# A change to a kernel

A Trainium2 kernel in Tile. Each change is traced through the code before it is run; then its result is given, and at the end why.

## The inputs

From the reference program:

~~~python
D_MODEL = 1024
BATCH = 1
SEQ = 256
DEPTH = 1
N_MEM = 256
EPS = 1e-6
MLSTM_HEADS = 4
MLSTM_HEAD_DIM = D_MODEL // MLSTM_HEADS
MLSTM_DIM = MLSTM_HEADS * MLSTM_HEAD_DIM
MLSTM_CHUNK = 128
CONV_WIDTH = 4
SGU_GROUPS = 8
SGU_GROUP_DIM = D_MODEL // SGU_GROUPS
SGU_DIM = SGU_GROUPS * SGU_GROUP_DIM
SGU_CHUNK = 128
N_BRANCH = 2
IN_WIDTHS = (2 * MLSTM_DIM, MLSTM_DIM, MLSTM_DIM, MLSTM_HEADS, MLSTM_HEADS, SGU_DIM, SGU_DIM, N_BRANCH * D_MODEL)
IN_DIM = sum(IN_WIDTHS)
SPLIT_POINTS = tuple(int(s) for s in np.cumsum(IN_WIDTHS)[:-1])
XATTN_HEADS = 4
XATTN_HEAD_DIM = D_MODEL // XATTN_HEADS
XATTN_DIM = XATTN_HEADS * XATTN_HEAD_DIM
MOE_GROUPS = 4
EXPERTS_PER_GROUP = 8
N_EXPERTS = MOE_GROUPS * EXPERTS_PER_GROUP
MOE_TOPK = 2
EXPERT_FF = D_MODEL // 2
MOE_BLOCK = 128
GRID_W = 64
CTX_LEN = 256
D_HYENA = 512
HYENA_ORDER = 2
FILTER_EMB = 33
FILTER_WIDTH = 64
FILTER_TARGET = 1e-2
FAST_DECAY_PCT = 0.3
SLOW_DECAY_PCT = 1.5
N_HEADS = 4
HEAD_DIM = 64
def setup_inputs(seed=0):
    out = dict(first_inputs(seed))
    for name, value in second_inputs(seed + 1).items():
        if name != "x":
            out[name + "_2"] = value
    return out
def setup_inputs(seed=0):
    import zlib
    import numpy as np
    out = dict(_drawn_inputs(seed))
    spreads = {}
    factors = {'norm_mix_g': 3.42,
     'b_gate': 8.0,
     'conv_b': 48.899,
     'mh_norm_g': 4.691,
     'sgu_norm_g': 5.064,
     'b_s': 4.104,
     'norm_x_g': 7.07,
     'norm_mem_g': 8.0,
     'b_rg': 64.0,
     'b_re': 37.744,
     'norm_f_g': 8.532,
     'b_ada_2': 3.325,
     'g_mix_post_2': 34.407,
     'g_ffn_pre_2': 2.725,
     'g_ffn_post_2': 36.074,
     'hy_conv_b_2': 28.69,
     'hy_f_b1_2': 18.183,
     'hy_f_b2_2': 19.125,
     'hy_f_b3_2': 4.639,
     'hy_f_freq_2': 25.343,
     'lambda_q1_2': 3.177,
     'lambda_k1_2': 170.824,
     'att_subln_g_2': 39.624,
     'norm_moe_g': 8.0,
     'w_rg': 3.051,
     'w_re': 3.004,
     'w1': 2.82,
     'g_mix_pre_2': 2.772,
     'hy_f_w1_2': 3.161,
     'hy_f_w2_2': 2.89,
     'hy_f_w3_2': 3.025,
     'lambda_q2_2': 8.0,
     'lambda_k2_2': 64.0}
    for name, (base, spread) in spreads.items():
        noise = np.random.default_rng([zlib.crc32(name.encode()), seed]).standard_normal(out[name].shape)
        drawn = base * np.exp(spread * noise) if base else spread * noise
        out[name] = __import__('jax').numpy.asarray(drawn.astype(out[name].dtype))
    for name, factor in factors.items():
        out[name] = (out[name] * factor).astype(out[name].dtype)
    return out
~~~

## The kernel

This version passes the check below. Parts that the changes do not touch are left out, as marked.

~~~python
import math
from contextlib import ExitStack
import numpy as np
import concourse.bass as bass
import concourse.tile as tile
from concourse import mybir
F32 = mybir.dt.float32
F32R = mybir.dt.float32r
BF16 = mybir.dt.bfloat16
I32 = mybir.dt.int32
AF = mybir.ActivationFunctionType
OP = mybir.AluOpType
AX = mybir.AxisListType
PSUM = bass.MemoryType.PSUM
P = 128
D = 1024
# ... lines 17 to 25 left out
WIDE = ("x", "mem", "w_in", "w_out", "w_xq", "w_xkv", "w_xo", "w1", "w3", "w2", "mh_norm_g", "sgu_norm_g", "b_gate", "b_if",
# ... lines 27 to 30 left out
def layout(inp):
# ... lines 32 to 36 left out
    g["l_wif"] = blocks(a["w_in"][0][:, 4096:4104])
    g["l_wr"] = blocks(np.concatenate([a["w_rg"][0], a["w_re"][0]], 1))
    g["l_br"] = np.concatenate([a["b_rg"][0], a["b_re"][0]])[None]
    g["l_wsT"] = a["w_s"][0].transpose(2, 0, 1)
# ... lines 41 to 79 left out
def body(nc, tc, I, out, dbg=None):
    with ExitStack() as ctx:
        _body(nc, tc, I, out, ctx, dbg or {})
def _body(nc, tc, I, out, ctx, dbg):
    V, A, G, T = nc.vector, nc.scalar, nc.gpsimd, nc.tensor
# ... lines 85 to 87 left out
    wk = ctx.enter_context(tc.tile_pool(name="wk", bufs=1))
    ps = ctx.enter_context(tc.tile_pool(name="ps", bufs=1, space=PSUM))
    def pool(name, side=None):
        kw = {"side": side} if side else {}
        return tc.tile_pool(name=name, bufs=1, reuse_waits="tile", **kw)
# ... lines 93 to 123 left out
    def wloads(wsrc, c0, n, KB=8):
        return [wload(wsrc[kb * P:(kb + min(4, KB - kb)) * P, c0:c0 + n], min(4, KB - kb), n) for kb in range(0, KB, 4)]
    def bcast(pl, src, n, off=0, eng=None, name=None, **kw):
        t = pl.tile([P, n], F32, name=name or "bc", **kw)
        (eng or nc.gpsimd).dma_start(t, bass.AP(tensor=src.tensor, offset=src.offset + off, ap=[[0, P], [1, n]]))
        return t
# ... lines 130 to 135 left out
    G.memset(nhalf, -0.5)
    w_in = I["w_in"][0]
    w_qk0 = [wtile(4, 512), wtile(4, 512)]
    def w_qk(k):
        return w_qk0[k // 4][:, k % 4:k % 4 + 2, :], w_in[k * P:(k + 2) * P, 0:512].rearrange("(k p) n -> p k n", p=P)
# ... lines 141 to 145 left out
    A.activation(wk.tile([P, 8], F32, name="warm", tag="rs8", bufs=4), nhalf, AF.Copy)
# ... lines 147 to 152 left out
    x = cst.tile([P, 2, D], F32, name="x")
# ... lines 154 to 159 left out
    bif = bcast(cst, I["b_if"], 8, name="bif")
    after, pend, last = [], [], {}
    def rsq(ss, k, mul, name="rs", pl=None):
# ... lines 163 to 166 left out
        G.tensor_scalar(r, ss, mul, EPS, op0=OP.mult, op1=OP.add)
        last["pool"] = G.tensor_tensor(r, r, nhalf[:, :k], op=OP.pow)
        return r
    def junk():
        return wk.tile([P, D], BF16, name="junk", tag="junk", bufs=1)
# ... lines 172 to 176 left out
    def hilo(hi, lo, src, sc=1.0):
        A.activation(hi, src, AF.Copy, scale=sc)
        V.scalar_tensor_tensor(lo, src, sc, f(hi), op0=OP.mult, op1=OP.subtract)
    def lo_of(lo, hi, src, g_, b):
        tb = wk.tile([P, S], F32, name="tb", tag="tb", bufs=1)[:, :lo.shape[1]]
        V.tensor_scalar(tb, src, g_, b, op0=OP.mult, op1=OP.add)
        V.tensor_tensor(lo, tb, f(hi), op=OP.subtract)
    def rows_of(dst, gcol):
        for hf in range(2):
            p = smp("rbc")
            for k in range(4):
                T.matmul(p[:, k * P:(k + 1) * P], gcol[:, 4 * hf + k:4 * hf + k + 1].to_broadcast([P, P]), ident,
# ... lines 189 to 196 left out
    def tr_split(src, KB, gcol=None, sc=1.0, bcol=None, hl=None, name="t", g="A"):
        hi, lo = hl if hl else (xTt(name + "h", g), xTt(name + "l", g))
        for kk in range(0, KB, 2):
# ... lines 200 to 203 left out
            for j in range(2):
# ... lines 205 to 207 left out
                else:
                    last["hi"] = A.activation(hi[:, k, :], pv[:, j, :], AF.Identity, bias=bcol[:, k:k + 1], scale=gcol[:, k:k + 1])
                    lo_of(lo[:, k, :], hi[:, k, :], pv[:, j, :], gcol[:, k:k + 1], bcol[:, k:k + 1])
        return hi, lo
    def split(w, n, place=None):
# ... lines 213 to 217 left out
        with tc.issue_after(last["sq"].ins) if "sq" in last else ExitStack():
            last["act"] = A.activation(h[:, :n], w, AF.Copy)
        last["dve"] = V.tensor_tensor(l[:, :n], w, f(h[:, :n]), op=OP.subtract)
        return h, l
    def dense(xh, xl, KB, ws, n, consume, ahead=None, tail=0):
        accs = [acc(), acc()]
        def products(k, t, h, l):
            s = slice(t * P, (t + 1) * P)
            p = accs[t][:, :n]
            T.matmul(p, xh[:, k, s], h[:, :n], start=k == 0, stop=False)
            T.matmul(p, xh[:, k, s], l[:, :n], start=False, stop=False)
            T.matmul(p, xl[:, k, s], h[:, :n], start=False, stop=k == KB - 1)
        held = []
        for k in range(KB):
            if ahead:
                ahead(k)
            held.append((k, split(ws[k // 4][:, k % 4, :], n)))
            if pend:
                pend.pop(0)()
            if k < KB - tail:
                for t in range(2):
                    products(k, t, *held[-1][1])
                held.pop()
            if k % 4 == 3 and after:
                after.pop(0)()
        for t in range(2):
            for k, hl in held:
                products(k, t, *hl)
            consume(t, accs[t][:, :n])
    def dense_T(xh, xl, KB, ws, n, consume, ahead=None):
        nb = n // P
        accs = [acc().rearrange("p (b s) -> p b s", b=2) for _ in range(0, nb, 2)]
        for k in range(KB):
            if ahead:
                ahead(k)
            h, l = split(ws[k // 4][:, k % 4, :], n)
            if pend:
                pend.pop(0)()
            for b in range(nb):
                s = slice(b * P, (b + 1) * P)
                p = accs[b // 2][:, b % 2, :]
                T.matmul(p, h[:, s], xh[:, k, :], start=k == 0 and b % 2 == 0, stop=False)
                T.matmul(p, h[:, s], xl[:, k, :], start=False, stop=False)
                T.matmul(p, l[:, s], xh[:, k, :], start=False, stop=k == KB - 1 and b in (nb - 1, b // 2 * 2 + 1))
            if k % 4 == 3 and after:
                after.pop(0)()
        for i, p in enumerate(accs):
            consume(i, p[:, :min(2, nb - 2 * i), :])
    def dense_tm(xh, xl, chunks, places, done=None):
        sp, i_ = [], 0
        for ws, n, _ in chunks:
            sp.append([])
            for k in range(8):
                sp[-1].append(split(ws[k // 4][:, k % 4, :], n, places[i_]))
                i_ += 1
        for t in range(2):
            s = slice(t * P, (t + 1) * P)
            for (ws, n, consume), hl in zip(chunks, sp):
                p = acc()[:, :n]
                for k, (h, l) in enumerate(hl):
                    T.matmul(p, xh[:, k, s], h[:, :n], start=k == 0, stop=False)
                    T.matmul(p, xh[:, k, s], l[:, :n], start=False, stop=False)
                    T.matmul(p, xl[:, k, s], h[:, :n], start=False, stop=k == 7)
                    if k % 4 == 3 and after:
                        after.pop(0)()
# ... lines 283 to 286 left out
        def place():
            return [pl.tile([P, 512], F32R, name=nm, tag=nm, bufs=bufs) for nm in ("sh", "sl")]
        return [place] * n
    def tr_t(src, t, hi, lo, gcol, bcol):
        s = slice(t * P, (t + 1) * P)
        for kk in (0, 4):
            p = tpp()
            for j in range(4):
                T.transpose(p[:, j * P:(j + 1) * P], src[:, (kk + j) * P:(kk + j + 1) * P], ident)
            for j in range(4):
                k = kk + j
                pj = p[:, j * P:(j + 1) * P]
                A.activation(hi[:, k, s], pj, AF.Identity, bias=bcol[:, k:k + 1], scale=gcol[:, k:k + 1])
                lo_of(lo[:, k, s], hi[:, k, s], pj, gcol[:, k:k + 1], bcol[:, k:k + 1])
    def copy_to(dst, **kw):
        def c(t, p):
            A.activation(dst[:, t, :], p, AF.Copy, **{k: v[:, t:t + 1] for k, v in kw.items()})
        return c
    mx = mixctx.enter_context(pool("mx"))
    def big(name, shape=(P, 2, D)):
        return mx.tile(list(shape), F32, name=name, tag="big", bufs=6)
    xh, xl = xTt("xmh", "A"), xTt("xml", "A")
    def x_hilo(k):
        hilo(xh[:, k, :], xl[:, k, :], xT0[:, k, :], col["norm_mix_g"][:, k:k + 1])
    for k in range(2):
        x_hilo(k)
    cbm = mx.tile([P, I["c_b"].shape[1]], F32, name="cbm")
    nc.sync.dma_start(cbm, I["c_b"])
    triu, maskT, maskN, sel127, nident = (cbm[:, k * P:(k + 1) * P] for k in range(5))
    rx = rsq(sumsq(x), 2, 1.0 / D, name="rx", pl=mx)
    rxh = mx.tile([P, 2], F32, name="rxh")
    V.tensor_scalar(rxh, rx, 0.5, None, op0=OP.mult)
    adac = cst.tile([P, 48, 2], F32, name="adac")
    mods = cst.tile([P, 7, 8], F32, name="mods")
    bada = col["b_ada_2"]
    def cond(pl, names):
        t = pl.tile([P, len(names), D], F32, name="cb")
        for i_, nm in enumerate(names):
            nc.gpsimd.dma_start(t[:, i_, :], bass.AP(tensor=I[nm].tensor, offset=I[nm].offset, ap=[[0, P], [1, D]]))
        return t
    def ada_steps(cb, n0, n1, k, tile_, ahead):
        w = {}
        ns = list(range(n0, n1, k))
        def load(i_):
            if i_ < len(ns):
                w[i_] = tile_()
                nc.gpsimd.dma_start(w[i_], I["l_waT"][ns[i_] * P:(ns[i_] + k) * P, :].rearrange("(k p) n -> p k n", p=P))
        def first():
            with tc.issue_after(last["act"].ins):
                A.activation(cb, cb, AF.Silu)
            with tc.issue_after(last["pool"].ins):
                for i_ in range(ahead):
                    load(i_)
        def step(i_):
            for b in range(k):
                n = ns[i_] + b
                for r_ in range(cb.shape[1]):
                    with tc.issue_after(last["dve"].ins):
                        V.scalar_tensor_tensor(junk(), w[i_][:, b, :], 1.0, cb[:, r_, :], op0=OP.mult, op1=OP.mult,
                                               accum_out=adac[:, n, r_:r_ + 1])
            load(i_ + ahead)
        return [first] + [lambda i_=i_: step(i_) for i_ in range(len(ns))]
    def make_mods():
        for r_ in range(2):
            V.tensor_tensor(adac[:, 0:16, r_], adac[:, 0:16, r_], bada[:, 0:16], op=OP.add)
            V.scalar_tensor_tensor(mods[:, r_, :], adac[:, 8:16, r_], 1.0, col["g_mix_pre_2"], op0=OP.add, op1=OP.mult)
            V.tensor_copy(mods[:, 5 + r_, :], adac[:, 0:8, r_])
    def make_mods2():
        V.tensor_tensor(adac[:, 16:40, 0], adac[:, 16:40, 0], bada[:, 16:40], op=OP.add)
        V.scalar_tensor_tensor(mods[:, 2, :], adac[:, 32:40, 0], 1.0, col["g_ffn_pre_2"], op0=OP.add, op1=OP.mult)
        V.tensor_tensor(mods[:, 3, :], adac[:, 16:24, 0], col["g_mix_post_2"], op=OP.mult)
    def make_mods3():
        V.tensor_tensor(adac[:, 40:48, 0], adac[:, 40:48, 0], bada[:, 40:48], op=OP.add)
        V.tensor_tensor(mods[:, 4, :], adac[:, 40:48, 0], col["g_ffn_post_2"], op=OP.mult)
    def none():
        pass
    with tc.issue_after(last["pool"].ins):
        cb = cond(mx, ("c_2", "c_ctx_2"))
    steps = ada_steps(cb, 0, 16, 1, lambda: wk.tile([P, 1, D], F32, name="waT", tag="xTB", bufs=2), 2)
    ada = [steps[0]] + [none] * 2
# ... lines 367 to 372 stand in the diff
        p = smp("row")
        for t in range(2):
            T.matmul(p[:, t * P:(t + 1) * P], src[:, t:t + 1].to_broadcast([P, P]), ident, start=True, stop=True)
        V.tensor_copy(dst, p[:, :S])
    def qk_chunk(ch):
        def c_qk(i_, p):
            if (ch, i_) == (0, 0):
                row_of(rxr, rx)
            qn = mx.tile([P, 2, S], F32, name="qn", tag="qn", bufs=2)
            def first():
                V.tensor_tensor(qn, p, rxr[:, None, :].to_broadcast([P, 2, S]), op=OP.mult)
            def conv(j):
                blk = ch * 4 + 2 * i_ + j
                pv = qn[:, j, :]
                y = mx.tile([P, S], F32, name="cy", tag="cy", bufs=3)
                A.activation(y, pv, AF.Identity, bias=cbc[:, blk:blk + 1], scale=cwc[:, 48 + blk:49 + blk])
                for tap_ in (2, 1, 0):
                    sh = 3 - tap_
                    V.scalar_tensor_tensor(y[:, sh:], pv[:, :S - sh], cwc[:, 16 * tap_ + blk:16 * tap_ + blk + 1],
                                           y[:, sh:], op0=OP.mult, op1=OP.add)
                A.activation((qT if blk < 8 else kT)[:, blk % 8, :], y, AF.Silu)
# ... lines 394 to 399 stand in the diff
    V.tensor_tensor(whl[:, :, 8:16], wif, f(whl[:, :, 0:8]), op=OP.subtract)
    def gate_logits():
        pz = smp("pz")
        for k in range(8):
            T.matmul(pz[0:16, :S], whl[:, k, :], xh[:, k, :], start=k == 0, stop=False)
            T.matmul(pz[0:8, :S], whl[:, k, 0:8], xl[:, k, :], start=False, stop=k == 7)
        zT = mx.tile([16, S], F32, name="zT")
        V.tensor_copy(zT, pz[0:16, :S])
        p = tpp()
        for t in range(2):
            T.transpose(p[:, 16 * t:16 * t + 16], zT[:, t * P:(t + 1) * P], ident[0:16, 0:16])
        pv = p[:, 0:32].rearrange("p (t n) -> p t n", t=2)
        zl = mx.tile([P, 2, 8], F32, name="zl")
        V.tensor_copy(zl, pv[:, :, 8:16])
        V.tensor_tensor(z, pv[:, :, 0:8], zl, op=OP.add)
        for t in range(2):
            V.scalar_tensor_tensor(z[:, t, :], z[:, t, :], rx[:, t:t + 1], bif, op0=OP.mult, op1=OP.add)
# ... lines 417 to 422 stand in the diff
    A.activation(sp, sp, AF.Exp, scale=-1.0)
    A.activation(sp, sp, AF.Ln, bias=1.0)
    lf = mx.tile([P, 2, 4], F32, name="lf")
    V.scalar_tensor_tensor(lf, zf, 0.0, sp, op0=OP.min, op1=OP.subtract)
    pb = smp("pb")
    T.matmul(pb[:, :8], triu, lf.rearrange("p c h -> p (c h)"), start=True, stop=True)
    b_ = mx.tile([P, 2, 4], F32, name="b_")
    V.tensor_copy(b_.rearrange("p c h -> p (c h)"), pb[:, :8])
    a_ = mx.tile([P, 2, 4], F32, name="a_")
    V.tensor_tensor(a_, zi, b_, op=OP.subtract)
    cm = mx.tile([P, 2, 4], F32, name="cm")
    for c in range(2):
        pa = smp("pa")
        for h in range(4):
            T.matmul(pa[:, h * P:(h + 1) * P], a_[:, c, h:h + 1].to_broadcast([P, P]), ident, start=True, stop=True)
        am = mx.tile([P, 4, P], F32, name="am", tag="am", bufs=1)
        V.tensor_tensor(am, pa.rearrange("p (h s) -> p h s", h=4), maskN[:, None, :].to_broadcast([P, 4, P]), op=OP.add)
        V.tensor_reduce(cm[:, c, :], am, AX.X, OP.max)
    M_ = mx.tile([P, 2, 4], F32, name="M_")
    mt = mx.tile([P, 2, 4], F32, name="mt")
    V.tensor_scalar(M_[:, 0, :], cm[:, 0, :], 0.0, None, op0=OP.max)
    V.tensor_tensor(mt[:, 0, :], b_[:, 0, :], M_[:, 0, :], op=OP.add)
    pl_ = smp("pl")
    T.matmul(pl_[:, 0:4], sel127, M_[:, 0, :], start=True, stop=True)
    T.matmul(pl_[:, 4:8], sel127, mt[:, 0, :], start=True, stop=True)
    ml = mx.tile([P, 2, 4], F32, name="ml")
    V.tensor_copy(ml.rearrange("p c h -> p (c h)"), pl_[:, :8])
    V.tensor_tensor(M_[:, 1, :], cm[:, 1, :], ml[:, 1, :], op=OP.max)
    V.tensor_tensor(mt[:, 1, :], b_[:, 1, :], M_[:, 1, :], op=OP.add)
    ex = mx.tile([P, 2, 4], F32, name="ex")
    V.tensor_tensor(ex[:, 0, :], a_[:, 0, :], ml[:, 0, :], op=OP.subtract)
    V.tensor_tensor(ex[:, 1, :], ml[:, 1, :], M_[:, 1, :], op=OP.subtract)
    A.activation(ex, ex, AF.Exp)
    em = mx.tile([P, 2, 4], F32, name="em")
    A.activation(em, mt, AF.Exp, scale=-1.0)
    ws, iw = ex[:, 0, :], ex[:, 1, :]
    DT = []
    for c in range(2):
        pm = smp("pm")
        for h in range(4):
            T.matmul(pm[:, h * P:(h + 1) * P], M_[:, c, h:h + 1].to_broadcast([P, P]), nident, start=True, stop=True)
        dt = mx.tile([P, 4, P], F32, name="dt%d" % c)
        V.tensor_tensor(dt, pm.rearrange("p (h s) -> p h s", h=4), maskT[:, None, :].to_broadcast([P, 4, P]), op=OP.add)
        for h in range(4):
            A.activation(dt[:, h, :], dt[:, h, :], AF.Exp, bias=a_[:, c, h:h + 1])
        DT.append(dt)
    qk_chunk(1)
    wsT = mx.tile([P, 8, P], F32, name="wsT")
    with tc.issue_after(last["pool"].ins):
        mhg = bcast(mx, I["mh_norm_g"], D, tag="gbc", bufs=2)
# ... lines 473 to 488 stand in the diff
        psd = smp("psd")
        s = slice(c * P, (c + 1) * P)
        for h in range(4):
            for db in range(2):
                T.matmul(psd[:, h * P:(h + 1) * P], kT[:, 2 * h + db, s], qT[:, 2 * h + db, s], start=db == 0, stop=db == 1)
        sd = mx.tile([P, 4, P], F32, name="sd%d" % c)
        V.scalar_tensor_tensor(sd, psd.rearrange("p (h s) -> p h s", h=4), 1.0 / 16, DT[c], op0=OP.mult, op1=OP.mult)
        SD.append(sd)
    for h in range(4):
        pk = tpp()
        for db in range(2):
            T.transpose(pk[:, db * P:(db + 1) * P], kT[:, 2 * h + db, 0:P], ident)
        kw = mx.tile([P, 256], F32, name="kw", tag="kw", bufs=2)
        V.tensor_scalar(kw, pk[:, :256], ws[:, h:h + 1], 1.0 / 16, op0=OP.mult, op1=OP.mult)
        C = mx.tile([P, 2, 257], F32, name="C", tag="C", bufs=2)
        for db in range(2):
            pc = smp("pc")
            T.matmul(pc[:, :257], kw[:, db * P:(db + 1) * P], vv[:, 0, h, :], start=True, stop=True)
            A.activation(C[:, db, :], pc[:, :257], AF.Copy)
        pn = smp("pn0")
        T.matmul(pn[:, :257], SD[0][:, h, :], vv[:, 0, h, :], start=True, stop=True)
        A.activation(num[:, 0, h, :], pn[:, :257], AF.Copy)
        pi = smp("pi")
        for db in range(2):
            T.matmul(pi[:, :257], qT[:, 2 * h + db, P:S], C[:, db, :], start=db == 0, stop=db == 1)
        it = mx.tile([P, 257], F32, name="it", tag="it", bufs=1)
        A.activation(it, pi[:, :257], AF.Copy, scale=iw[:, h:h + 1])
        pn = smp("pn1")
        T.matmul(pn[:, :257], SD[1][:, h, :], vv[:, 1, h, :], start=True, stop=True)
        V.tensor_tensor(num[:, 1, h, :], pn[:, :257], it, op=OP.add)
    dd = mx.tile([P, 8], F32, name="dd")
    den = num[:, :, :, 256:257].rearrange("p c h o -> p (c h o)")
    V.scalar_tensor_tensor(dd, den, -1.0, den, op0=OP.mult, op1=OP.max)
    V.tensor_tensor(dd, dd, em.rearrange("p c h -> p (c h)"), op=OP.max)
    V.reciprocal(dd, dd)
    hs = mx.tile([P, 8], F32, name="hs")
    for c in range(2):
        for h in range(4):
            q = 4 * c + h
            A.activation(junk()[:, :256], num[:, c, h, :256], AF.Square, scale=dd[:, q:q + 1], accum_out=hs[:, q:q + 1])
    r2 = rsq(hs, 8, 1.0 / 256)
    V.tensor_tensor(r2, r2, dd, op=OP.mult)
    vn, uu = big("vn"), big("uu")
    for base, dst in ((5128, vn), (4104, uu)):
        for ch in range(2):
            def c_g(t, p, ch=ch, dst=dst):
                A.activation(dst[:, t, ch * 512:(ch + 1) * 512], p, AF.Gelu_apprx_tanh, scale=rx[:, t:t + 1])
            dense(xh, xl, 8, wloads(w_in, base + ch * 512, 512), 512, c_g)
        if dst is vn:
            r = rsq(sumsq(vn), 2, 1.0 / D)
            for t in range(2):
                V.scalar_tensor_tensor(vn[:, t, :], vn[:, t, :], r[:, t:t + 1], sgg, op0=OP.mult, op1=OP.mult)
            ya = big("ya")
            for c in range(2):
                for h in range(4):
                    q = 4 * c + h
                    V.scalar_tensor_tensor(ya[:, c, h * 256:(h + 1) * 256], num[:, c, h, :256], r2[:, q:q + 1],
                                           mhg[:, h * 256:(h + 1) * 256], op0=OP.mult, op1=OP.mult)
    for g in range(8):
        p = smp("pmix")
        gs = slice(g * P, (g + 1) * P)
        pv = p[:, :256].rearrange("p (c d) -> p c d", c=2)
        T.matmul(pv, wsT[:, g, :], vn[:, :, gs], start=True, stop=True)
        V.scalar_tensor_tensor(uu[:, :, gs], pv, col["b_s"][:, g:g + 1], uu[:, :, gs], op0=OP.add, op1=OP.mult)
    for ch in range(2):
        def c_o(t, p, ch=ch):
            th = mx.tile([P, 512], F32, name="tho", tag="tho", bufs=2)
            A.activation(th, p, AF.Tanh, scale=rxh[:, t:t + 1])
            y = ya[:, t, ch * 512:(ch + 1) * 512]
            V.scalar_tensor_tensor(y, th, 1.0, y, op0=OP.add, op1=OP.mult)
        dense(xh, xl, 8, wloads(w_in, 3072 + ch * 512, 512), 512, c_o)
    for br, dst in ((1, uu), (0, ya)):
        bg = bcast(mx, I["b_gate"], D, off=br * D, tag="gbc", bufs=2)
        for ch in range(2):
            def c_gt(t, p, ch=ch, dst=dst, bg=bg, br=br):
                s = slice(ch * 512, (ch + 1) * 512)
                th = mx.tile([P, 512], F32, name="tho", tag="tho", bufs=2)
                V.scalar_tensor_tensor(th, p, rx[:, t:t + 1], bg[:, s], op0=OP.mult, op1=OP.add)
                A.activation(th, th, AF.Tanh, scale=0.5)
                V.scalar_tensor_tensor(dst[:, t, s], th, 1.0, dst[:, t, s], op0=OP.add, op1=OP.mult)
                if br == 0:
                    V.scalar_tensor_tensor(ya[:, t, s], uu[:, t, s], 2.0, ya[:, t, s], op0=OP.mult, op1=OP.add)
            dense(xh, xl, 8, wloads(w_in, 6152 + br * D + ch * 512, 512), 512, c_gt)
    while after:
        after.pop(0)()
    yh, yl = tr_split(ya, 8, sc=0.25, name="y", g="B")
    mixctx.close()
    kvctx = ExitStack()
    pp2 = kvctx.enter_context(pool("pp2", "right"))
    kTc, vc = pp2.tile([P, 4, S], F32, name="kTc"), pp2.tile([P, 2, 512], F32, name="vc")
    wbctx = ExitStack()
    NB = 9
    wpB = wbctx.enter_context(tc.tile_pool(name="wpB", bufs=NB, side="right", reuse_waits="tile"))
    set_ring([wpA] * NA + [wpB] * NB)
    xactx = ExitStack()
    xa = xactx.enter_context(pool("xa"))
    def b8(name, shape=(P, 8, S)):
        return xa.tile(list(shape), F32, name=name, tag="b8", bufs=3)
    def add_x(ch):
        def c(t, p):
            xs = x[:, t, ch * 512:(ch + 1) * 512]
            V.tensor_tensor(xs, p, xs, op=OP.add)
        return c
    def to_T(dst, nat):
        for kk in (0, 2):
            V.tensor_copy(dst[:, kk:kk + 2, :], tr4(nat, kk))
    def xnat(name):
        return xa.tile([P, 2, 512], F32, name=name, tag="nat", bufs=1)
    later = {}
    for nm, chs in (("w_out", (0, 1)), ("w_xkv", (0,)), ("w_xq", (0, 1)), ("w_xkv", (1, 2, 3))):
        for ch in chs:
            later[nm, ch] = lambda nm=nm, ch=ch: wloads(I[nm][0], ch * 512, 512)
    order = [("w_out", 0), ("w_out", 1), ("w_xkv", 0), ("w_xq", 0), ("w_xq", 1), ("w_xkv", 1), ("w_xkv", 2), ("w_xkv", 3)]
    W = {k: later[k]() for k in order[:2]}
    memT, memn = b8("memT"), b8("memn", (P, 2, D))
    nc.sync.dma_start(memT, I["l_memT"].rearrange("p (k s) -> p k s", k=8))
    nc.sync.dma_start(memn, I["mem"][0].rearrange("(t p) d -> p t d", p=P))
    W.update({k: later[k]() for k in order[2:]})
    for ch in range(2):
        dense(yh, yl, 8, W["w_out", ch], 512, add_x(ch), tail=4 * ch)
    mh, ml_ = xTt("memh", "A"), xTt("meml", "A")
    with tc.issue_after(last["dve"].ins):
        for k in range(8):
            hilo(mh[:, k, :], ml_[:, k, :], memT[:, k, :], col["norm_mem_g"][:, k:k + 1])
    rm = rsq(sumsq(memn), 2, 1.0 / D, name="rm", pl=xa)
    kTx, vx, qTx = b8("kTx"), b8("vx", (P, 2, D)), b8("qTx")
    tap("x1", x)
    rx1 = rsq(sumsq(x), 2, 1.0 / D, name="rx1", pl=xa)
    sc1 = xa.tile([P, 2, 2], F32, name="sc1")
    for i_, c_ in enumerate((-1.0 / 16, 1.0 / 16)):
        G.tensor_scalar(sc1[:, i_, :], rx1, c_, None, op0=OP.mult)
    xh, xl = tr_split(x, 8, col["norm_x_g"], name="xx", g="B")
    def keys(ch):
        nat = xnat("knat")
        dense(mh, ml_, 8, W["w_xkv", ch], 512, copy_to(nat, scale=rm))
        to_T(kTx[:, 4 * ch:4 * ch + 4, :], nat)
    def queries(ch):
        def c_xq(i_, p):
            A.activation(qTx[:, 4 * ch + 2 * i_:4 * ch + 2 * i_ + 2, :], p, AF.Copy)
        dense_T(xh, xl, 8, W["w_xq", ch], 512, c_xq)
    def softmax(ch):
        for h in (2 * ch, 2 * ch + 1):
# ... lines 631 to 640 left out
            for t in range(2):
                pe = xa.tile([P, S], F32, name="pe", tag="pe", bufs=2)
                A.activation(pe, pv[:, t, :], AF.Exp, bias=mxx[:, 0, t:t + 1], scale=sc1[:, 1, t:t + 1],
# ... lines 644 to 657 left out
    wxo = [wloads(I["w_xo"][0], ch * 512, 512) for ch in range(2)]
    wck = [wloads(I["w_in_2"][0], 2048 + ch * 512, 512) for ch in range(2)]
    for ch in range(2, 4):
        dense(mh, ml_, 8, W["w_xkv", ch], 512, copy_to(vx[:, :, (ch - 2) * 512:(ch - 1) * 512], scale=rm))
# ... lines 662 to 669 left out
    cx = b8("cx", (P, 2, D))
    for t in range(2):
        nc.gpsimd.dma_start(cx[:, t, :], I["ctx_2"][0, t * P:(t + 1) * P, :])
    rc = rsq(sumsq(cx), 2, 1.0 / D)
# ... lines 674 to 676 left out
    for ch in range(2):
        dense(oh, ol, 8, wxo[ch], 512, add_x(ch))
# ... lines 679 to 684 left out
    brt = bcast(mo, I["l_br"], 36, name="brt")
# ... lines 686 to 694 left out
    for kk in range(0, 8, 2):
        pv = tr4(x, kk)
        A.activation(xmT[:, kk, :], pv[:, 0, :], AF.Copy, scale=g_moe[:, kk:kk + 1])
        V.tensor_scalar(xmT[:, kk + 1, :], pv[:, 1, :], g_moe[:, kk + 1:kk + 2], None, op0=OP.mult)
    rxm = rsq(sumsq(x), 2, 1.0 / D, name="rxm", pl=mo)
# ... lines 700 to 703 left out
    xnh, xnl = (xTt(n, "A", F32R, (P, 2, D)) for n in ("xnh", "xnl"))
    for t in range(2):
        A.activation(xnh[:, t, :], x[:, t, :], AF.Copy, scale=rxm[:, t:t + 1])
# ... lines 707 to 712 left out
    def first_max(src, dst, desc, shape, name):
# ... lines 714 to 716 left out
        return m, [
            lambda: V.tensor_reduce(m, src, AX.X, OP.max),
            lambda: V.tensor_tensor(dst, src, m[tuple(ax)].to_broadcast([P] + shape), op=OP.is_equal),
            lambda: V.tensor_tensor(dst, dst, desc, op=OP.mult),
            lambda: V.tensor_reduce(w, dst, AX.X, OP.max),
            lambda: V.tensor_tensor(dst, dst, w[tuple(ax)].to_broadcast([P] + shape), op=OP.is_equal)]
# ... lines 723 to 729 left out
    d8 = desc32[:, None, None, 0:8].to_broadcast([P, 2, 4, 8])
    gmx, s0 = first_max(gl, goh, desc4[:, None, :].to_broadcast([P, 2, 4]), [2, 4], "fg")
# ... lines 732 to 739 left out
    gb4 = goh[:, :, :, None].to_broadcast([P, 2, 4, 8])
    for k in range(2):
        V.tensor_tensor(E4[k], E4[k], gb4, op=OP.mult)
# ... lines 743 to 751 left out
    with tc.issue_after(chain.ins):
# ... lines 753 to 756 left out
    V.tensor_tensor(sl, pv, ebase[:, None, :].to_broadcast([P, 2, 32]), op=OP.add)
    V.tensor_scalar(far, pv, float(CAP), 1e6, op0=OP.is_ge, op1=OP.mult)
    V.tensor_tensor(sl, sl, far, op=OP.add)
# ... lines 760 to 762 left out
    V.tensor_tensor(tm, Ef, sl[:, None, :, :].to_broadcast([P, 2, 2, 32]), op=OP.mult)
    V.tensor_reduce(dest, tm, AX.X, OP.add)
    pre_ = mo.tile([P, 3, 32], F32, name="pre")
    def gather(iot, d1, d2, xg):
# ... lines 767 to 770 left out
        for k in range(8):
# ... lines 772 to 775 left out
            A.activation(xg[:, k, :], p[:, :256], AF.Copy, scale=g_moe[:, k:k + 1])
# ... lines 777 to 784 left out
    def ctx_k():
        def c_kc(i_, p):
            A.activation(kTc[:, 2 * i_:2 * i_ + 2, :], p, AF.Copy)
        dense_T(ch_, cl_, 8, wck[0], 512, c_kc)
    def ctx_v():
        dense(ch_, cl_, 8, wck[1], 512, copy_to(vc))
# ... lines 791 to 794 left out
    V.tensor_tensor(ge, gl, gmx[:, :, None].to_broadcast([P, 2, 4]), op=OP.subtract)
# ... lines 796 to 802 left out
        V.tensor_tensor(m, m, goh, op=OP.mult)
# ... lines 804 to 808 left out
    V.tensor_scalar(den2, ee, 1.0, None, op0=OP.add)
# ... lines 810 to 813 left out
    def bc_rows(dst, src):
        p = smp("prow")
        for k in range(2):
            for t in range(2):
                T.matmul(p[:, k * S + t * P:k * S + (t + 1) * P], src[:, k, t:t + 1].to_broadcast([P, P]), ident,
# ... lines 819 to 849 left out
    def overflow(n_over):
        with tc.If(n_over > 0):
# ... lines 852 to 861 left out
            V.tensor_tensor(lsf, ordn[0:1, None, :].to_broadcast([1, 8, 32]),
                            iota[0:1, 0:8, None].to_broadcast([1, 8, 32]), op=OP.is_equal)
            oe = op_.tile([1, 32], F32, name="oe")
            V.tensor_tensor(oe, ov[0:1, :], iota[0:1, 0:32], op=OP.mult)
            V.tensor_tensor(lsf, lsf, oe[:, None, :].to_broadcast([1, 8, 32]), op=OP.mult)
# ... lines 867 to 873 left out
            for k, e in enumerate(Ek):
                V.tensor_tensor(tm_, e, ordn[:, None, :].to_broadcast([P, 2, 32]), op=OP.mult)
# ... lines 876 to 886 left out
            with tc.For_i(0, n_over, 1):
# ... lines 888 to 903 left out
                for st in range(2):
# ... lines 905 to 909 left out
                    for q in range(2):
                        A.activation(ohT[q][:, :, st * P:(st + 1) * P],
                                     p[:, 2 * q * P:2 * (q + 1) * P].rearrange("p (q s) -> p q s", q=2), AF.Copy)
# ... lines 913 to 941 left out
    def filters():
# ... lines 943 to 973 left out
        def inverse():
            for ri in range(2):
# ... lines 976 to 979 left out
                A.activation(dft[:, 2 + ri], p.rearrange("p (b s) -> p b s", b=2), AF.Copy, scale=(1 - 2 * ri) / 256.0)
# ... lines 981 to 1005 left out
        def fH(n, ri):
            src = st["src"][ri]
            for fb_ in range(2):
# ... lines 1009 to 1011 left out
                if ri == 0:
                    for k in range(4):
                        T.matmul(p[:, k * P:(k + 1) * P], col["hy_bias_2"][:, 4 * n + k:4 * n + k + 1].to_broadcast([P, P]),
                                 ident, start=False, stop=k == 3)
                A.activation(Hf[:, n, ri, fb_, :], p, AF.Copy)
# ... lines 1017 to 1019 left out
    def wide_ring():
        late["fctx"].close()
        wc = late["wc"]
        late["nfg"] = wc.enter_context(pool("nfg", "right")).tile([P, D], F32, name="nfg")
# ... lines 1024 to 1026 left out
    def norm_part(t, hf, xs):
        if not (t or hf):
            late["xr"] = xTt("xr", "A", F32, (P, 2, D))
# ... lines 1030 to 1036 left out
        for i_, v in enumerate((x, late["xr"])):
            v, d = (v[:, 0, :], late["sq0"][:, i_:i_ + 1]) if t == 0 else (v[:, 1, s], late["sq"][:, i_, hf:hf + 1])
            last["sq"] = A.activation(junk()[:, :v.shape[1]], v, AF.Square, accum_out=d)
    hooks = {3: lambdas, 4: filters, 13: wide_ring}
    for j in range(NE // 2):
# ... lines 1042 to 1060 left out
        V.tensor_tensor(sg, sg, hp[1], op=OP.mult)
# ... lines 1062 to 1065 left out
        A.activation(hT, p.rearrange("p (q s) -> p q s", q=4), AF.Copy)
# ... lines 1067 to 1092 left out
    r2 = wk.tile([P, 2], F32, name="r2", tag="rs2", bufs=4)
    V.tensor_scalar(r2, s12[:, :, 0], EPS / D, EPS * EPS, op0=OP.mult, op1=OP.add)
    V.scalar_tensor_tensor(r2, s12[:, :, 1], 1.0 / D, r2, op0=OP.mult, op1=OP.add)
    r2pow = G.tensor_tensor(r2, r2, nhalf[:, :2], op=OP.pow)
    with tc.issue_after(r2pow.ins):
        r1 = rsq(s12[:, :, 0], 2, 1.0 / D)
    xs2 = xTt("xs2", "A", F32, (P, 2, D))
    for t in range(2):
        V.tensor_scalar(xs2[:, t, :], xr[:, t, :], r2[:, t:t + 1], None, op0=OP.mult)
    xh, xl = tr_split(xs2, 8, mods[:, 0, :], bcol=mods[:, 5, :], name="x2", g="B")
    with tc.issue_after(last["hi"].ins):
        for t in range(2):
            A.activation(x[:, t, :], xr[:, t, :], AF.Copy, scale=r1[:, t:t + 1])
# ... lines 1106 to 1113 left out
    steps = ada_steps(cb2, 16, 40, 1, lambda: hy.tile([P, 1, D], F32, name="waT", tag="waT", bufs=2), 2)
    after.extend(steps + [make_mods2])
    parts = hy.tile([P, 12, S], F32, name="parts", tag="parts", bufs=1)
    hcw, hcb = col["hy_conv_w_2"], col["hy_conv_b_2"]
    for ch in range(3):
        def c_h(i_, p, ch=ch):
            for j in range(2):
                b = ch * 4 + 2 * i_ + j
                pv, y = p[:, j, :], parts[:, b, :]
                A.activation(y, pv, AF.Identity, bias=hcb[:, b:b + 1], scale=hcw[:, 12 + b:13 + b])
                V.scalar_tensor_tensor(y[:, 1:], pv[:, :S - 1], hcw[:, b:b + 1], y[:, 1:], op0=OP.mult, op1=OP.add)
                V.scalar_tensor_tensor(y[:, :S - 1], pv[:, 1:], hcw[:, 24 + b:25 + b], y[:, :S - 1], op0=OP.mult, op1=OP.add)
        dense_T(xh, xl, 8, wloads(w_in2, ch * 512, 512), 512, c_h)
    z2h = z2l = None
    zt = parts[:, 0:4, :]
    for n in range(2):
        zn = u4("zn")
        for t in range(2):
# ... lines 1132 to 1134 left out
            A.activation(zn[:, t, :], p, AF.Copy)
# ... lines 1136 to 1168 left out
    for ch in range(2):
        nat = hy.tile([P, 2, 512], F32, name="qk2", tag="nat", bufs=2)
        dense(xh, xl, 8, wloads(w_in2, 1536 + ch * 512, 512), 512, copy_to(nat))
        rt = u4("rt")
        for t in range(2):
# ... lines 1174 to 1176 left out
            for x_ in range(2):
                V.tensor_tensor(r4[:, :, :, x_, :], q4[:, :, :, 1 - x_, :], s4[:, None, :, x_, :].to_broadcast([P, 8, 2, 16]), op=OP.mult)
            qv = nat[:, t, :].rearrange("p (h c) -> p h c", h=8)
            V.tensor_tensor(qv, qv, rope[:, 0, t, None, :].to_broadcast([P, 8, 64]), op=OP.mult)
            V.tensor_tensor(nat[:, t, :], nat[:, t, :], rt[:, t, :], op=OP.add)
        for kk in (0, 2):
            p = tr4(nat, kk)
            A.activation((qT2, kTn)[ch][:, kk:kk + 2, :], p, AF.Copy)
    aT6 = hy.tile([P, 6, 4, P], F32, name="aT6", tag="parts", bufs=1)
    aTs = [aT6[:, i_] for i_ in range(6)] + [hy.tile([P, 4, P], F32, name="aT%d" % i_) for i_ in range(2)]
    def softmaxes(t, h):
# ... lines 1188 to 1194 left out
        for i_ in range(2):
            V.tensor_reduce(st[:, i_, 0:1], ps_[i_], AX.X, OP.max)
            V.tensor_scalar(st[:, i_, 0:1], st[:, i_, 0:1], -0.125, None, op0=OP.mult)
            A.activation(pe[:, i_, :], ps_[i_], AF.Exp, bias=st[:, i_, 0:1], scale=0.125, accum_out=st[:, i_, 1:2])
# ... lines 1199 to 1205 left out
        A.activation(aTs[4 * t + h], p.rearrange("p (m s) -> p m s", m=4), AF.Copy)
    for t in range(2):
        for h in range(4):
            softmaxes(t, h)
        if after:
            after.pop(0)()
    dense(xh, xl, 8, wloads(w_in2, 2560, 512), 512, copy_to(vn2))
    gts = [xTt("gts%d" % br, "A", F32) for br in range(2)]
    def gate(br, ch):
        def c_g2(i_, p):
            A.activation(gts[br][:, 4 * ch + 2 * i_:4 * ch + 2 * i_ + 2, :], p, AF.Tanh, scale=0.5)
        dense_T(xh, xl, 8, wloads(w_in2, 3072 + br * D + ch * 512, 512), 512, c_g2)
# ... lines 1218 to 1221 left out
    for t in range(2):
# ... lines 1223 to 1228 left out
        for h in range(4):
            A.activation(junk()[:, :P], oo[:, t, h * P:(h + 1) * P], AF.Square, scale=2.0 ** -40,
# ... lines 1231 to 1235 left out
    V.tensor_tensor(r, r, om, op=OP.mult)
# ... lines 1237 to 1241 left out
    V.tensor_scalar(sub4, col["att_subln_g_2"].to_broadcast([P, 4]), 1.0 - 0.2, None, op0=OP.mult)
# ... lines 1243 to 1246 left out
    for br, (bh, bl, wn) in enumerate(((z2h, z2l, "w_hy_up_2"), (oh, ol, "w_att_up_2"))):
        for ch in range(2):
# ... lines 1249 to 1255 left out
            dense_T(bh, bl, 4, wloads(I[wn][0], ch * 512, 512, KB=4), 512, c_up2)
    while after:
        after.pop(0)()
# ... lines 1259 to 1264 left out
    def post(gcol):
        gb = tp2.tile([P, D], F32, name="gb", tag="bc", bufs=1)
        rows_of(gb, gcol)
        ys = [tp2.tile([P, D], F32, name="py", tag="py", bufs=2) for t in range(2)]
# ... lines 1269 to 1275 left out
        def add(t, n=D):
            s2 = wk.tile([P, 1], F32, name="s2", tag="ss", bufs=4)
            V.tensor_tensor(s2, ss[:, t, 0:1], ss[:, t, 1:2], op=OP.add)
            r = rsq(s2, 1, 1.0 / D)
            for s in (slice(c, c + n) for c in range(0, D, n)):
# ... lines 1281 to 1284 left out
    xh, xl = xTt("xfh", "A"), xTt("xfl", "A")
    def ffn_in(t):
# ... lines 1287 to 1289 left out
        r = rsq(ss, 1, 1.0 / D)
        V.tensor_scalar(ys[t], x[:, t, :], r, None, op0=OP.mult)
        tr_t(ys[t], t, xh, xl, mods[:, 2, :], adac[:, 24:32, 0])
    spctx = ExitStack()
    sp = spctx.enter_context(pool("sp"))
    dense_tm(mh2, ml2, [(wloads(I["w_out_2"][0], ch * 512, 512), 512, use(ch)) for ch in range(2)],
# ... lines 1296 to 1300 left out
    after += [none] * 3
    for st_ in ada_steps(cb3, 40, 48, 1, lambda: ff.tile([P, 1, D], F32, name="waT", tag="waT", bufs=1), 1):
        after += [st_, none]
    after.append(make_mods3)
# ... lines 1305 to 1307 left out
    for c0 in range(0, DFF, 512):
# ... lines 1309 to 1314 left out
        wg, wu = wloads(I["w_ffn_gate_2"][0], c0, n), wloads(I["w_ffn_up_2"][0], c0, n)
        if c0 == 0:
            dense_tm(xh, xl, [(wg, n, c_sg), (wu, n, c_up)], [None] * 4 + in_pool(ff, 10, 10) + [None] * 2)
# ... lines 1318 to 1329 left out
        dense_T(xh, xl, 8, wg, n, c_sgT)
        dense_T(xh, xl, 8, wu, n, c_upT)
    while after:
        after.pop(0)()
    use, add, ys = post(mods[:, 4, :])
    for ch in range(2):
        dense(fh, fl, NK, wloads(I["w_ffn_down_2"][0], ch * 512, 512, KB=NK), 512, use(ch), tail=4 * ch)
# ... lines 1337 to 1340 left out
_INS = ["x", "mem", "norm_mix_g", "w_in", "b_gate", "b_if", "conv_w", "conv_b", "mh_norm_g", "sgu_norm_g", "w_s", "b_s",
# ... lines 1342 to 1347 left out
def kernel(**inputs):
# ... lines 1349 to 1355 left out
    out = nc.dram_tensor("out_0_dram", (1, S, D), F32, kind="ExternalOutput").ap()
# ... lines 1357 to 1360 left out
~~~

## The check

Each version is built for the chip and then run in the instruction-level simulator with its race detector on. The run must end, and the outputs must be finite and agree with the reference within bounds. A version can fail by a data race, a semaphore race, a deadlock, NaN or inf, wrong values, a read of memory that it has not written, or a refusal by the build. The simulator fills memory that was never written with NaN and refuses most reads of bytes that still belong to an earlier tile. Tile gives a tile its slot at its first write; tiles of one tag take their slots in the order in which the code first writes them, while other ready work may be reordered; a deadlock over slots is found when the kernel is built. The race detector takes semaphore waits and drains, with what follows from them, as order. Queue order serves between TensorE's matmuls and transposes, except in the row-tile case below; on another engine it does not order a compute instruction's write after an earlier compute instruction's read, whatever the distance. It also counts as data races, when nothing orders them, two engines on one PSUM bank and 32-partition quadrant, reads included; two matmuls from different row tiles of one tiling mode into one bank and quadrant; and two Pool instructions in which different Q7 cores both read or both write the same 16 partitions, the cores being counted from each operand's start partition. A wait on an engine's compute instruction covers its earlier compute instructions. Most reads of SBUF or PSUM bytes last written under another tensor's name are refused, padding included.

## Change 1, to the kernel above

~~~diff
--- before.py
+++ after.py
@@ -367,6 +367,7 @@
     for i_ in range(1, 17, 2):
         ada += [steps[i_], steps[i_ + 1], none]
     ada.append(make_mods)
+    after += [none] * 5 + ada[:1] + ada[2:]
     cwc, cbc = col["conv_w"], col["conv_b"]
     rxr = mx.tile([P, S], F32, name="rxr")
     def row_of(dst, src):
@@ -394,6 +395,13 @@
             pend.extend([lambda: (first(), conv(0)), lambda: conv(1)])
         dense_T(xh, xl, 8, wloads(w_in, ch * 512, 512) if ch else w_qk0, 512, c_qk,
                 None if ch else lambda k: k < 6 and x_hilo(k + 2))
+    vv = big("vv", (P, 2, 4, 257))
+    G.memset(vv[:, :, :, 256:257], 1.0)
+    def v_chunk(ch):
+        def c_v(t, p):
+            A.activation(vv[:, t, 2 * ch:2 * ch + 2, 0:256], p.rearrange("p (h d) -> p h d", h=2), AF.Copy,
+                         scale=rx[:, t:t + 1])
+        dense(xh, xl, 8, wloads(w_in, 2048 + ch * 512, 512), 512, c_v)
     z = mx.tile([P, 2, 8], F32, name="z")
     whl = mx.tile([P, 8, 16], F32R, name="whl")
     A.activation(whl[:, :, 0:8], wif, AF.Copy)
@@ -417,6 +425,7 @@
     qT, kT = big("qT", (P, 8, S)), big("kT", (P, 8, S))
     qk_chunk(0)
     gate_logits()
+    v_chunk(0)
     zi, zf = z[:, :, 0:4], z[:, :, 4:8]
     sp = mx.tile([P, 2, 4], F32, name="sp")
     V.scalar_tensor_tensor(sp, zf, -1.0, zf, op0=OP.mult, op1=OP.max)
@@ -473,16 +482,9 @@
         sgg = bcast(mx, I["sgu_norm_g"], D, tag="gbc", bufs=2)
         nc.gpsimd.dma_start(wsT, I["l_wsT"])
         last["pool"] = G.tensor_tensor(wsT, wsT, triu[:, None, :].to_broadcast([P, 8, P]), op=OP.mult)
-    for ch in range(2, 4):
-        qk_chunk(ch)
-    after += ada
-    vv = big("vv", (P, 2, 4, 257))
-    G.memset(vv[:, :, :, 256:257], 1.0)
-    for ch in range(2):
-        def c_v(t, p, ch=ch):
-            A.activation(vv[:, t, 2 * ch:2 * ch + 2, 0:256], p.rearrange("p (h d) -> p h d", h=2), AF.Copy,
-                         scale=rx[:, t:t + 1])
-        dense(xh, xl, 8, wloads(w_in, 2048 + ch * 512, 512), 512, c_v)
+    qk_chunk(2)
+    v_chunk(1)
+    qk_chunk(3)
     num = big("num", (P, 2, 4, 257))
     SD = []
     for c in range(2):
~~~

### Trace

1. Hunks in order.
   - Hunk 1: `after += [none] * 5 + ada[:1] + ada[2:]` moves ahead of the first chunk. It touches the `after` queue, `cb`, `adac` and the `waT` tiles.
   - Hunk 2: `vv` (tag "big", `(P, 2, 4, 257)`), its ones-column memset and `v_chunk(ch)` are defined before `qT, kT`.
   - Hunk 3: `v_chunk(0)` follows `gate_logits()`.
   - Hunk 4: the loop over chunks 2 and 3 and both value products go; `qk_chunk(2)`, `v_chunk(1)`, `qk_chunk(3)` replace them, directly before `num` and `SD`.

2. Hunk 1, the queue. `ada` holds 1 + 2 + 8·3 + 1 = 28 entries, so `after` gets 5 + 1 + 26 = 32. Each 8-k product pops two, at k = 3 and k = 7. The first trips, `qk_chunk(0)`, `v_chunk(0)` and `qk_chunk(1)`, make six pops: five `none`, then `steps[0]` at k = 7 of `qk_chunk(1)`. It reads `last["act"]`, set by the earlier `split` calls, and `last["pool"]`, set by `rsq` for `rx`. Both names exist. Through chunk 3 there are 12 pops; the ten later gate products (vn, uu, tho, gates) make 20, giving 32. `make_mods` is last, and `while after:` stands behind it. The queue empties.

3. Hunk 2, slots. First writes under "big" become vv (memset), qT, kT, num, vn, ya, uu: seven tiles on six slots, where before they were qT, kT, vv, num, vn, ya, uu. The seventh, `uu`, is first written in the second gelu product, behind every read of vv, qT and kT in the state loop in program order. A slot can be freed without waiting on `uu`. The tag's largest size is 2·4·257·4 = 8224 bytes, as `num` already needs. No growth.

4. Hunk 2, operands. `c_v` is ScalarE from PSUM to SBUF, with a `[P,1]` scale from `rx`, finished by `rsq` above it. The view `vv[:, t, 2*ch:2*ch+2, 0:256]` covers heads 0–1, then 2–3. The memset fills column 256 of all eight (t, h), so the 257-wide reads of `vv` are covered.

5. Does the deferred convolution still run before its readers? `c_qk` does not write qT or kT itself. It does `pend.extend([lambda: (first(), conv(0)), lambda: conv(1)])`. `dense_T` calls `consume` after its k loop, for `nb` = 4 giving two accumulators, so each chunk leaves four entries. The printed pops are `if pend: pend.pop(0)()` inside the k loops of `dense` and `dense_T`; a chunk's entries are therefore traced only in a following product.

6. Following the queue.
   - Chunk 0 leaves blocks 0–3; `v_chunk(0)` pops four of its eight chances.
   - Chunk 1 leaves 4–7; `qk_chunk(2)` pops them.
   - Chunk 2 leaves 8–11; `v_chunk(1)` pops them.
   - Chunk 3 leaves 12–15, that is `kT[:, 4:8, :]`, since `blk % 8` is 4 to 7. Nothing pops these before `num = big(...)`. In the old order, the first value product after chunk 3 did so.

7. What reads first? For c = 0 the code issues `T.matmul(psd[:, h * P:(h + 1) * P], kT[:, 2 * h + db, s], ...)`. With h = 0, 1 it reads blocks 0–3, written by the `Silu` activations of chunk 2. With h = 2, db = 0 it reads `kT[:, 4, 0:128]`, whose only printed writer is still in `pend`. The transposes for h = 2, 3 read the same blocks. The entries run only in the first gelu product, `dense(xh, xl, 8, wloads(w_in, base + ch * 512, 512), ...)` with base 5128, traced after all those reads. Tile derives dependencies from traced order, so the late write becomes a write after the reads and cannot move ahead. On every schedule the matmul sees bytes that kT never wrote.

8. Could an unprinted line flush it? Between `qk_chunk(3)` and `psd` the diff shows only `num`, `SD` and the loop header. The bodies of `smp` and `tpp` are left out, so nothing is rested on them.

9. Remaining place: chunk 3's accumulators stay live until the gelu product. Its k = 0 pop traces `first` for i_ = 0 before the products there, the same pattern as any chunk followed by a product; no separate cycle is visible.

10. Weighing: hunks 1 to 3 close. The stranded chunk-3 convolution leaves half of kT unwritten when scores for heads 2 and 3 are formed, certain on every schedule. The first symptom should be the read of memory never written, or of another tile's bytes in that slot. NaN in the scores is the same fault seen a step later. Forecast: failure by that read.

Verdict before the run: it reads memory that it has not written, or goes out of bounds (chance of passing: 3 in 100).

### Result

The version read memory that it had not written, or went out of bounds.

~~~text
RuntimeError: Attempt to read data for sbuf tensor kT_125 (id: 32) accessed memory that's uninitialized
~~~

## Trying a fix

Steps 5 to 7 found this fault: `kT_125` in the message is `kT`, whose blocks 4 to 7 wait in `pend` when `psd` is traced. A repair must empty `pend` between `qk_chunk(3)` and `SD`; draining there keeps the new order of products, which a swap would alter.

~~~diff
--- before.py
+++ after.py
@@ -486,4 +486,6 @@
     v_chunk(1)
     qk_chunk(3)
+    while pend:
+        pend.pop(0)()
     num = big("num", (P, 2, 4, 257))
     SD = []
~~~

The drain traces the four entries of chunk 3 before any score, so all eight blocks of `kT` have writers ahead of their readers. Entries keep their order, so `qn` and `cy` rotate as before, and no tile or pop of `after` is added. The remaining risk is a second fault from the earlier `waT` loads or the new slot order under "big", hidden until now; both look sound in printed lines. Chance of passing: 88 in 100.

The patched version passed the check.

The passing run confirms that the drain writes the missing blocks before the scores, and neither feared second fault appeared; it was not run on a chip. The patch cures the fault. It gives up spreading chunk 3's convolution over a product's k loop. "must empty `pend` between `qk_chunk(3)` and `SD`" is too narrow: a drain after `SD = []`, ahead of the loop, would serve. Placing `qk_chunk(3)` before `v_chunk(1)` would serve as well, and within the quoted bound: the k loop of `v_chunk(1)` would then pop chunk 3's four entries.

## Why change 1 failed

The rule comes from the code: a queued write exists only once popped, and a read traced before it cannot depend on it. Before the change, the `c_v` products stood between `qk_chunk(3)` and the scores, and their k loops popped its entries. A chip would be harmed too (not run): the scores of heads 2 and 3 would use stale SBUF bytes.

The trace in hindsight. The forecast was right; steps 5 to 7 decided it.

Step 3 is false in "first written in the second gelu product": counted per `dense` call, as steps 2 and 7 count, `uu` is first written in the third, after two for `vn`. Its conclusion about slots is unaffected.

The recounts of 28 and 32 queue entries, 12 plus 20 pops and 8224 bytes hold. Step 8 named the left-out `smp` and `tpp` and rested nothing on them; the failing result shows that `smp` did not flush `pend` before the failing read, and says nothing of `tpp`, which is not called between `qk_chunk(3)` and the scores.

Step 9's finding of no separate cycle is borne out as far as slots go: a deadlock over slots is found when the kernel is built, and the failing version was built and reached the simulator. The patched version then ran to its end.

To carry over. When calls are reordered around a queue of deferred closures, list for each call what it leaves queued and which later call pops it, and check that the pop is traced before the first read of what the closure writes.
